# A change to a kernel

A Trainium2 kernel in raw Bass. Each change is traced through the code before it is run; then its result is given, and at the end why.

## The inputs

From the reference program:

~~~python
D_MODEL = 1024
BATCH = 1
SEQ = 256
DEPTH = 2
GRID_W = 64
CHUNK = 128
EPS = 1e-6
MIX_WIDTH = D_MODEL
RET_HEADS = 8
RET_DH = (MIX_WIDTH // 2) // RET_HEADS
RET_WIDTH = RET_HEADS * RET_DH
ROPE_BASE = 10000.0
NA_HEADS = 8
NA_DH = (MIX_WIDTH // 2) // NA_HEADS
NA_WIDTH = NA_HEADS * NA_DH
NA_WIN_R = 8
NA_WIN_C = 16
NA_QBLK = 16
AB_IN_DIM = 4 * RET_WIDTH + 3 * NA_WIDTH
SSD_INNER = 2 * D_MODEL
SSD_HEADDIM = 64
SSD_HEADS = SSD_INNER // SSD_HEADDIM
SSD_GROUPS = 4
SSD_HPG = SSD_HEADS // SSD_GROUPS
SSD_STATE = 128
SSD_CONV = 5
SSD_XBC = SSD_INNER + 2 * SSD_GROUPS * SSD_STATE
SSD_IN_DIM = SSD_INNER + SSD_XBC + 2 * SSD_HEADS
FFN_DIM = 2816
FFN_CONV = 3
N_EVEN = (DEPTH + 1) // 2
N_ODD = DEPTH // 2
DEPTH_2 = 1
HEAD_DIM = 64
MOBA_HEADS = 8
NSA_HEADS = 8
NSA_GROUPS = 2
NSA_HPG = NSA_HEADS // NSA_GROUPS
N_HEADS_TOTAL = MOBA_HEADS + NSA_HEADS
MOBA_WIDTH = MOBA_HEADS * HEAD_DIM
NSA_WIDTH = NSA_HEADS * HEAD_DIM
NSA_KV_WIDTH = NSA_GROUPS * HEAD_DIM
def setup_inputs(seed=0):
    out = dict(first_inputs(seed))
    for name, value in second_inputs(seed + 1).items():
        if name != "x":
            out[name + "_2"] = value
    return out
def setup_inputs(seed=0):
    import zlib
    import numpy as np
    out = dict(_drawn_inputs(seed))
    spreads = {}
    factors = {'c_conv_b': 3.436,
     'norm_w_2': 5.67,
     'q_norm_a_2': 8.0,
     'k_norm_a_2': 8.0,
     'q_norm_b_2': 8.0,
     'k_norm_cmp_2': 8.0,
     'k_norm_sel_2': 8.0,
     'k_norm_win_2': 8.0,
     'cmp_pos_k_2': 8.0,
     'cmp_w1_k_2': 4.325,
     'cmp_w2_k_2': 4.534,
     'cmp_pos_v_2': 8.0,
     'rel_bias_2': 3.754}
    for name, (base, spread) in spreads.items():
        noise = np.random.default_rng([zlib.crc32(name.encode()), seed]).standard_normal(out[name].shape)
        drawn = base * np.exp(spread * noise) if base else spread * noise
        out[name] = jnp.asarray(drawn.astype(out[name].dtype))
    for name, factor in factors.items():
        out[name] = (out[name] * factor).astype(out[name].dtype)
    return out
~~~

## The kernel

This version passes the check below. Parts that the changes do not touch are left out, as marked.

~~~python
from contextlib import ExitStack
import numpy as np
import concourse.bass as bass
from concourse import mybir
ALU = mybir.AluOpType
ACT = mybir.ActivationFunctionType
F32 = mybir.dt.float32
F32R = mybir.dt.float32r
AXX = mybir.AxisListType.X
P = 128
S = 256
NT = S // P
D = 1024
KD = D // P
# ... lines 15 to 27 left out
NRAW, NHI, NLO = 4, 3, 3
# ... lines 29 to 38 left out
    def done(self, family, key=0, by=1):
        s = self.sem(family)
        self.count[family] += by
        assert (family, key) not in self.marks or by == 16, (family, key)
        self.marks[(family, key)] = self.count[family]
        return s, by
    def at(self, family, key=0):
        s = self.sem(family)
        if self.known is None:
            return s, max(1, self.marks.get((family, key), 1))
        return s, self.known[(family, key)]
# ... lines 50 to 54 left out
def shape_constants():
    i = np.arange(P)
    ident = np.eye(P)
# ... lines 58 to 70 left out
    nm = np.where((kc[None] >= c0) & (kc[None] < c0 + 16), 0.0, NEG)
# ... lines 72 to 79 left out
    at, n = {}, 0
    for name, a in parts:
        at[name] = (n, n + a.shape[1])
# ... lines 83 to 112 left out
def build(nc, I, out, known):
    ctx = ExitStack()
    with ctx:
        C = Counts(nc, ctx, known)
        done, at = C.done, C.at
        def sb(name, shape, dt=F32):
            return ctx.enter_context(nc.sbuf_tensor(name, shape, dt))
        PS = ctx.enter_context(nc.psum_tensor("PS", [P, 8, 512], F32))
        x = sb("x", [P, NT, D])
        hn = sb("hn", [P, NT, D])
        Th = sb("Th", [P, 16, S], F32R)
        Tl = sb("Tl", [P, 16, S], F32R)
# ... lines 125 to 151 left out
        ident = cc("ident")
        def col(name, j=0):
            c = col_at[name] + j
            return cols[:, c:c + 1]
        slots, slot_no = [], {}
# ... lines 157 to 224 left out
        for a, nm in enumerate(("GA", "GB")):
            for n in range(2):
                tm((nm, n), w2, GM + D * a + 512 * n)
        for nm, w in (("YA", I["w_branch_a_2"][0]), ("YB", I["w_branch_b_2"][0])):
# ... lines 229 to 236 left out
        hi_of = lambda n: whi[split_no[n] % NHI]
        lo_of = lambda n: wlo[split_no[n] % NLO]
        def split_at(n, step):
            return split[min(split_no[n] + step, len(split) - 1)]
        def view(a, *shape):
            n = int(np.prod(shape))
            v = A[:, a:a + n]
            if len(shape) == 2:
                v = v.rearrange("p (a b) -> p a b", a=shape[0])
            elif len(shape) == 3:
                v = v.rearrange("p (a b c) -> p a b c", a=shape[0], b=shape[1])
            return v
        rqk = [view(1024 * i, NT, 512) for i in range(2)]
        nabias = view(0, NH, 6 * GW)
        rv, rg, nv = (view(3072 + 1024 * i, NT, 512) for i in range(3))
# ... lines 252 to 300 left out
        kcT = view(13952, 32)
        w2c = view(13984, 2, 2, DH)
        gb = view(14240, NT, 24)
        gbr = gpost[0:24, 512:768]
        cpr = view(14288, NT, P)
        cpt = view(14544, NT, P)
# ... lines 307 to 312 stand in the diff
        negs = A[0:16, 7552:7936]
        relb = A[0:32, 7936:7952]
        t5r = A[0:16, 13600:13984]
        chain = {}
        def link(eng, name, ins):
# ... lines 318 to 324 stand in the diff
            return at("w_lo_v" if n in by_vector else "w_lo", n)
        def xbc_bank(g, j):
            return (3, 2, 2 if g else 1)[j]
        sums_before, kept_before = {}, {}
        for g in range(SG):
            b = slot_no[(("bc", g + 1), 0)] if g + 1 < SG else slot_no[("mo1", 0)]
# ... lines 331 to 335 left out
        def norm_bank(l):
            return 0 if l in (2, 4) else 4
# ... lines 338 to 346 left out
        def _(sp):
# ... lines 348 to 377 left out
            for n, (parts, width) in enumerate(slots):
# ... lines 379 to 386 left out
                if n == slot_no[("nv", 0)]:
                    sp.wait_ge(*at("na_rows"))
                    sp.wait_ge(*at("turned", ("rk", 3)))
# ... lines 390 to 397 left out
                if n >= NRAW:
                    sp.wait_ge(*(at("w_used", n - NRAW) if n - NRAW in whole else low(n - NRAW)))
                    if n == NRAW:
                        sp.wait_ge(*low_half(0))
# ... lines 402 to 412 left out
        def _(pool):
# ... lines 414 to 419 left out
            for n, (parts, width) in enumerate(slots):
# ... lines 421 to 427 left out
                if n >= NLO:
                    pool.wait_ge(*at("w_used", split_at(n, -NLO)))
                step = min(512, width // 2)
                for c in range(0 if n else width // 2, width, step):
# ... lines 432 to 434 left out
                    i = nc.gpsimd.tensor_tensor(lo_of(n)[:, c:e], raw[n % NRAW][:, c:e],
                                                hi_of(n)[:, c:e].bitcast(F32), ALU.subtract)
                    if n in halved and e == width // 2:
# ... lines 438 to 440 left out
        def _(pe):
            mm = nc.tensor.matmul
            def three(o, wh, wl, ah, al, first, last, moving_w):
                if moving_w:
                    mm(o, ah, wh, start=first, stop=False)
                    mm(o, ah, wl, start=False, stop=False)
                    return mm(o, al, wh, start=False, stop=last)
                mm(o, wh, ah, start=first, stop=False)
                mm(o, wh, al, start=False, stop=False)
                return mm(o, wl, ah, start=False, stop=last)
            def slot_tm(name, b0, kt0, first, last, ncol=512, nk=4, fresh=None, f0=None, mid=None, mid_at=None):
                n = slot_no[name]
                pe.wait_ge(*(low_half(n) if n in halved else low(n)))
                h, l = hi_of(n), lo_of(n)
                for k in range(nk):
                    if n in halved and k == nk // 2:
                        pe.wait_ge(*low(n))
                    if mid and k == (mid_at or nk // 2):
                        mid()
                    if fresh:
                        pe.wait_ge(*at("T_lo", (fresh, (kt0 % KD if f0 is None else f0) + k)))
                    for t in range(NT):
                        i = three(PS[:, b0 + t, 0:ncol], h[:, k * ncol:(k + 1) * ncol], l[:, k * ncol:(k + 1) * ncol],
                                  Th[:, kt0 + k, t * P:(t + 1) * P], Tl[:, kt0 + k, t * P:(t + 1) * P],
                                  first and k == 0, last and k == nk - 1, True)
                i.then_inc(*done("w_used", n))
            def block_tm(name, b0, fresh=None):
                slot_tm((name, 0), b0, 0, True, False, fresh=fresh)
                slot_tm((name, 1), b0, 4, False, True, fresh=fresh)
# ... lines 470 to 481 stand in the diff
                        i = three(PS[:, b, m * S:(m + 1) * S], h[:, c:c + P], l[:, c:c + P], Th[:, k, :], Tl[:, k, :],
                                  k == 0, k == KD - 1, False)
                if 1 in halves:
                    i.then_inc(*done("w_used", n))
            def slot_dn(name, ah, al, first, b0=4, mid=None, halves=(0, 1)):
                n = slot_no[name]
                if 0 in halves:
                    pe.wait_ge(*low(n))
                h, l = hi_of(n), lo_of(n)
                order = [(k, t, hf) for k in halves for t in range(NT) for hf in range(2)]
                for j, (k, t, hf) in enumerate(order):
                    if mid and j == 4:
                        mid()
                    c = k * D + hf * 512
                    i = three(PS[:, b0 + 2 * t + hf, :], h[:, c:c + 512], l[:, c:c + 512], ah(k, t), al(k, t),
                              first and k == 0, False, True)
                if 1 in halves:
                    i.then_inc(*done("w_used", n))
            def last_two(names, acts, ready, b0=4, mid=None, by_tile=None):
                ns = [slot_no[name] for name in names]
                for t in range(NT):
                    for s, n in enumerate(ns):
                        if t == 0:
                            pe.wait_ge(*low(n))
# ... lines 506 to 509 left out
                        h, l = hi_of(n), lo_of(n)
                        ah, al = acts[s]
                        for hf in range(2):
                            if mid and (t, s, hf) == (0, 0, 1):
                                mid()
                            for k in range(2):
                                c = k * D + hf * 512
                                i = three(PS[:, b0 + 2 * t + hf, :], h[:, c:c + 512], l[:, c:c + 512], ah(k, t), al(k, t),
# ... lines 518 to 520 left out
                        if t == NT - 1:
                            i.then_inc(*done("w_used", n))
            def tr(o, src, idn):
                return nc.tensor.transpose(o, src, idn)
            def to_T(name, src, nk, b0, k0=0):
                for k in range(k0, nk):
                    for t in range(NT):
                        i = tr(PS[:, b0 + k // 2, (k % 2) * S + t * P:(k % 2) * S + (t + 1) * P],
                               src[:, t, k * P:(k + 1) * P], ident)
                    i.then_inc(*done("turned", (name, k)))
            def warm(bank, n):
                for _ in range(n):
# ... lines 533 to 549 stand in the diff
                for k in range(KD):
                    if k % 4 == 0:
                        pe.wait_ge(*at("n_hn", (l, t, k // 4)))
                    i = tr(PS[:, norm_bank(l) + k // 2, (k % 2) * S + t * P:(k % 2) * S + (t + 1) * P],
                           hn[:, t, k * P:(k + 1) * P], ident)
                    if k % 2:
                        i.then_inc(*done("turned", (("n", l, t), k)))
            def first_block():
                tile_T(4, 0)
                for t in range(NT):
                    for hf in range(2):
                        n = slot_no[("qa", hf)]
                        if t == 0:
                            pe.wait_ge(*(low_half(n) if hf else low(n)))
                        h, w = hi_of(n), lo_of(n)
                        for k in range(4):
                            if (t, hf, k) == (0, 1, 2):
                                pe.wait_ge(*low(n))
                            if (t, hf, k) == (0, 1, 3):
                                tile_T(4, 1)
                            kk = 4 * hf + k
                            pe.wait_ge(*at("T_lo", (("n", 4, t), kk)))
                            i = three(PS[:, 4 + t, :], h[:, k * 512:(k + 1) * 512], w[:, k * 512:(k + 1) * 512],
# ... lines 573 to 578 stand in the diff
                for t in range(NT):
                    if t == 0:
                        pe.wait_ge(*low(nz))
                    h, w = hi_of(nz), lo_of(nz)
                    for k in range(4):
                        pe.wait_ge(*at("T_lo", (("n", 2, t), k)))
                        i = three(PS[:, 4 + t, :], h[:, k * 512:(k + 1) * 512], w[:, k * 512:(k + 1) * 512],
                                  Th[:, k, t * P:(t + 1) * P], Tl[:, k, t * P:(t + 1) * P], k == 0, False, True)
                    if t:
                        i.then_inc(*done("w_used", nz))
                    else:
                        pe.wait_ge(*low(nd))
                        pe.wait_ge(*at("x", (1, 1, 1)))
                    h, w = hi_of(nd), lo_of(nd)
                    for k in range(KD):
                        if (t, k) == (0, 6):
                            tile_T(2, 1)
                        pe.wait_ge(*at("T_lo", (("n", 2, t), k)))
                        i = three(PS[0:64, 6, t * P:(t + 1) * P], h[:, 64 * k:64 * k + 64], w[:, 64 * k:64 * k + 64],
                                  Th[:, k, t * P:(t + 1) * P], Tl[:, k, t * P:(t + 1) * P], k == 0, k == KD - 1, False)
                i.then_inc(*done("w_used", nd))
            def out_slot(name, j, kt, fresh, mid=None, halves=(0, 1)):
                pe.wait_ge(*at("T_lo", fresh))
                slot_dn((name, j), lambda k, t: Th[:, kt + k, t * P:(t + 1) * P],
                        lambda k, t: Tl[:, kt + k, t * P:(t + 1) * P], j == 0, 0, mid, halves)
            def out_last(name, n, kts, fresh=(), mid=None, by_tile=None):
                tiles = lambda T, kt: lambda k, t: T[:, kt + k, t * P:(t + 1) * P]
                last_two([(name, n - 2), (name, n - 1)], [(tiles(Th, kt), tiles(Tl, kt)) for kt in kts],
                         [("T_lo", f) for f in fresh], 0, mid, by_tile)
            def ffn(l):
                for i in range(FI + 1):
# ... lines 610 to 619 stand in the diff
                            pe.wait_ge(*at("f_alo", (l, j)))
                            slot_dn(("D", l, j), tiles(aTh, j % 2), tiles(aTl, j % 2), j == 0)
                pair = (FI - 2, FI - 1)
                last_two([("D", l, j) for j in pair], [(tiles(aTh, j % 2), tiles(aTl, j % 2)) for j in pair],
                         [("f_alo", (l, j)) for j in pair])
            pe.wait_ge(*at("load_ident"))
            pe.wait_ge(*at("load_mix0"))
            tr(PS[:, 0, 0:8], rowm, ident[0:8, 0:8]).then_inc(*done("mix0_T"))
            norm_T(0)
            pe.wait_ge(*at("mix0_col"))
            block_tm("rq", 0, ("n", 0))
            block_tm("rk", 2)
            pe.wait_ge(*at("lg"))
            pe.wait_ge(*at("load_rows"))
            for r in range(NR):
                i = tr(PS[:, 4 + r // 4, (r % 4) * P:(r % 4 + 1) * P], rowb[:, r, :], ident)
            i = tr(PS[:, 6, 0:8], rowb[0:8, NR, :], ident[0:8, 0:8])
# ... lines 637 to 639 left out
            pe.wait_ge(*read(("rq", 1)))
            block_tm("rv", 0)
            pe.wait_ge(*at("cols_act"))
            pe.wait_ge(*at("cols"))
            for a, nm in enumerate(("rq", "rk")):
                pe.wait_ge(*at("rope", (nm, 1)))
                to_T(nm, rqk[a], 4, 4 + 2 * a)
            pe.wait_ge(*read(("rk", 1)))
            slot_fm(("nq", 0), 2)
            pe.wait_ge(*at("rT", ("rq", 1)))
            pe.wait_ge(*at("rT", ("rk", 1)))
# ... lines 651 to 659 left out
            def ret_out(h):
                pe.wait_ge(*at("r_m", h))
                if h == 0:
                    pe.wait_ge(*read(("rv", 1)))
                for t in range(NT):
                    for s in range(NT):
                        a = (1 - s) * S + t * P
                        i = mm(PS[:, 6 + t, h * DH:(h + 1) * DH], msc[h % 2][:, a:a + P],
                               rv[:, s, h * DH:(h + 1) * DH], start=s == 0, stop=s == NT - 1)
                i.then_inc(*done("r_pv", h))
            for p in range(NH // 2):
                ret_scores(p)
                if p < 2:
                    slot_fm(("nq", 1), 3, halves=(p,))
                else:
                    if p == 2:
                        pe.wait_ge(*read(("rv", 1)))
                    slot_fm(("nk", 0), 0, halves=(p - 2,))
                ret_out(2 * p)
                ret_out(2 * p + 1)
            slot_fm(("nk", 1), 1)
            pe.wait_ge(*read(("nq", 1)))
            block_tm("rg", 2)
            def pairs(tag, heads, causal, hook):
                n = len(heads) // 2
                def turn(i):
# ... lines 686 to 688 left out
                    for t in range(NT):
                        for c in range(t + 1 if causal else NT):
                            o = tr(PS[:, 6, (2 * t + c) * P:(2 * t + c + 1) * P], sc[i % 2][:, t, c * P:(c + 1) * P], ident)
# ... lines 692 to 729 left out
            def na_value(hf):
                if hf == 0:
                    pe.wait_ge(*read(("nk", 1)))
                slot_tm(("nv", hf), 0, 4 * hf, hf == 0, hf == 1, mid=turn_ret if hf else None, mid_at=2)
# ... lines 734 to 736 left out
            def mo_first():
                pe.wait_ge(*read(("nv", 1)))
                pe.wait_ge(*at("T_lo", ("y0a", 3)))
# ... lines 740 to 744 left out
            pe.wait_ge(*read(("nk", 1)))
            pe.wait_ge(*at("gn_c", 1))
            pairs("na", [operands(h, nqT, nkT, h // 2, lambda c, h=h: nv[:, c, h * DH:(h + 1) * DH]) for h in range(NH)], False,
                  keyed({(0, "a"): (lambda: na_value(0),), (0, "b"): (lambda: na_value(1),), (1, "a"): (mo_first,),
                         (2, "a"): (lambda: out_slot("mo0", 1, 10, ("y0a", 3), halves=(0,)),),
# ... lines 750 to 756 stand in the diff
                if g == SG:
                    ssd_out(j, mid)
                elif j == 0:
                    if g >= 1:
                        pe.wait_ge(*at("c_cnv", (g - 1, 1)))
                    slot_fm((("bc", g), 0), xbc_bank(g, 2), mid=mid)
                elif j == 1:
                    if g >= 1:
                        pe.wait_ge(*at("c_cnv", (g - 1, 0)))
                    slot_fm((("xs", g), 0), 3, mid=mid)
                elif j == 2:
                    if g >= 1:
                        pe.wait_ge(*at("c_cnv", (g, 2)))
                    slot_fm((("xs", g), 1), 2, mid=mid)
                elif j == 3:
                    if g >= 2:
                        pe.wait_ge(*read((("z", g - 1), 1)))
                    slot_tm((("z", g), 0), 0, 0, True, False, mid=mid, mid_at=3)
                else:
                    slot_tm((("z", g), 1), 0, 4, False, True, mid=mid)
            def ssd_out(j, mid=None):
# ... lines 778 to 781 left out
                out_slot("mo1", j, (8 + 2 * j) % 16, (("y", j // 2), 2 * (j % 2) + 1), mid)
# ... lines 783 to 785 left out
            def last_turn(c):
                pe.wait_ge(*at("s_yl", c))
                for k in range(4):
                    i = tr(PS[:, 7 - c, k * P:(k + 1) * P], hn[:, c, 512 + k * P:512 + (k + 1) * P], ident)
                i.then_inc(*done("turned", ("yl", c)))
            def ssd(g):
                last = g == SG - 1
                def turned_x():
                    pe.wait_ge(*at("cv", (g, 1)))
                    pe.wait_ge(*(at("s_m", (g - 1, 3)) if g else read((("z", 0), 1))))
                    for t in range(NT):
                        for j in range(4):
                            i = tr(PS[:, 4 + t, j * P:(j + 1) * P], cvb[:, j, t * P:(t + 1) * P], ident)
# ... lines 799 to 807 left out
                for c in range(NT):
                    tr(PS[:, 6, c * P:(c + 1) * P], bct[g % 2][:, 0, c * P:(c + 1) * P], ident)
# ... lines 810 to 826 left out
                ssd_slot(g + 1, 2, mid=(lambda: ssd_turn(g - 1)) if g else None)
# ... lines 828 to 835 left out
                def tile_diag(c):
                    if g and not c:
                        pe.wait_ge(*at("T_lo", (("y", g - 1), 3)))
# ... lines 839 to 844 left out
                if last:
                    ssd_slot(g + 1, 5, mid=lambda: last_turn(0))
# ... lines 847 to 859 left out
            for t in range(NT):
                i = tr(PS[:, 7, S + 64 * t:S + 64 * t + 64], dtr[:, t * P:(t + 1) * P], ident[0:64, 0:64])
            i.then_inc(*done("dt_T"))
            ssd_slot(0, 1)
            ssd_slot(0, 2)
            slot_tm((("z", 0), 1), 4, 4, False, True, mid=run_sums)
# ... lines 866 to 872 stand in the diff
            def head_T(nm, a, b0):
                pe.wait_ge(*read((nm, 1)))
                to_T(nm, hn[:, :, 512 * (a % 2):512 * (a % 2) + 512], 4, b0)
            pe.wait_ge(*read(("qa", 1)))
            block_tm("va", 0)
            head_T("qa", 0, 4)
# ... lines 879 to 884 left out
            pe.wait_ge(*low(n))
            for k in range(KD):
                i = three(PS[0:24, 0, 0:S], hi_of(n)[:, 24 * k:24 * k + 24], lo_of(n)[:, 24 * k:24 * k + 24],
                          Th[:, k, :], Tl[:, k, :], k == 0, k == KD - 1, False)
            i.then_inc(*done("w_used", n))
            pe.wait_ge(*at("hT", (0, 1)))
            pe.wait_ge(*at("hT", (1, 1)))
            def gates_T():
                pe.wait_ge(*at("gb_row"))
                for t in range(NT):
                    i = tr(PS[:, 0, 256 + 24 * t:256 + 24 * t + 24], gbr[:, t * P:(t + 1) * P], ident[0:24, 0:24])
                i.then_inc(*done("gb_T"))
            def cmp_hidden(a, j):
# ... lines 898 to 907 left out
                i.then_inc(*done("w_used", n))
# ... lines 909 to 925 left out
            def cmp_keys_T():
                pe.wait_ge(*at("c_kn"))
                tr(PS[:, 1, 0:32], kcm[0:32, 0, :], ident[0:32, 0:32]).then_inc(*done("c_kt"))
# ... lines 929 to 938 left out
            def cmp_turn():
                pe.wait_ge(*at("c_p"))
                for t in range(NT):
                    i = tr(PS[:, 0, t * P:(t + 1) * P], cpr[:, t, :], ident)
# ... lines 943 to 959 left out
            def branch_a(n):
                pe.wait_ge(*(read((("GB", 1), 1)) if n else at("T_lo", ("y2a", 3))))
# ... lines 962 to 973 left out
            G = lambda nm, n, hf: lambda: gate(nm, n, hf)
# ... lines 975 to 1000 left out
        def _(act):
            nxt = [0]
            def high(upto):
                while nxt[0] <= min(upto, NS - 1):
                    n = nxt[0]
                    if n in whole:
                        nxt[0] += 1
                        continue
                    parts, width = slots[n]
                    act.wait_ge(*at(f"w_raw{n % NRAW}", n))
                    if n >= NHI:
                        act.wait_ge(*at("w_used", split_at(n, -NHI)))
                    hf = width // 2
                    act.activation(hi_of(n)[:, 0:hf], raw[n % NRAW][:, 0:hf], ACT.Copy).then_inc(*done("w_hi_half", n))
                    act.activation(hi_of(n)[:, hf:width], raw[n % NRAW][:, hf:width], ACT.Copy).then_inc(*done("w_hi", n))
                    nxt[0] += 1
            def high_part(n, hf):
                assert nxt[0] == n or hf == 0
                nxt[0] = n
                half = slots[n][1] // 2
                if hf == 0:
                    act.wait_ge(*at(f"w_raw{n % NRAW}", n))
                    act.wait_ge(*at("w_used", split_at(n, -NHI)))
                act.activation(hi_of(n)[:, hf * half:(hf + 1) * half], raw[n % NRAW][:, hf * half:(hf + 1) * half], ACT.Copy)\
                    .then_inc(*done(("w_hi_half", "w_hi")[hf], n))
                nxt[0] += hf
            def used(name, ahead=True):
                n = slot_no[name]
                high(split_at(n, 2))
                act.wait_ge(*at("w_used", n))
                if ahead:
                    high(split_at(n, 3))
            def sqrt_of(key, o, i, width):
                act.activation(o, i, ACT.Sqrt, scale=1.0 / width, bias=eps[0:o.shape[0], 0:1]).then_inc(*done("root", key))
            def T_hi(name, nk, kt0, b0, gains, k0=0):
                for k in range(k0, nk):
                    if k % 2 == 0:
                        act.wait_ge(*at("turned", (name, k + 1)))
                    src = PS[:, b0 + k // 2, (k % 2) * S:(k % 2 + 1) * S]
                    g = gains(k)
                    act.activation(Th[:, kt0 + k, :], src, ACT.Identity, scale=1.0 if g is None else g)\
                        .then_inc(*done("T_hi", (name, k)))
            def norm(l, gain):
                act.wait_ge(*at("eps"))
                act.activation(st[:, 157:158], eps[:, 0:1], ACT.Sqrt)
                for t in range(NT):
# ... lines 1047 to 1050 left out
                    if t == 1:
                        high(0)
                act.wait_ge(*at("mix0_T"))
                act.activation(cols[:, col_at["mix0"]:col_at["mix0"] + 8], PS[:, 0, 0:8], ACT.Copy)\
                    .then_inc(*done("mix0_col"))
                act.wait_ge(*at("mix0_col"))
                T_hi(("n", l), KD, 0, norm_bank(l), lambda k: col(gain, k))
            def post_norm(l, last, gain, b0=4):
                n = slot_no[last]
                def squares(t, hf):
                    act.wait_ge(*(at("w_used", n) if (t, hf) == (1, 1) else at("sum", (n, t, hf))))
# ... lines 1062 to 1071 left out
                def normed(t):
                    for hf in range(2):
                        act.wait_ge(*at("x", (l, t, hf)))
                        c = 16 + 2 * t + hf
                        act.activation(hn[:, t, 512 * hf:512 * hf + 512], x[:, t, 512 * hf:512 * hf + 512], ACT.Square, scale=RD,
                                       accum_out=st[:, c:c + 1]).then_inc(*done("n_ss", (l + 1, t, hf)))
                    act.wait_ge(*at("n_eps", (l + 1, t)))
                    act.wait_ge(*at("n_ss", (l + 1, t, 1)))
                    act.activation(st[:, 2 + t:3 + t], st[:, 17 + 2 * t:18 + 2 * t], ACT.Sqrt, bias=st[:, 20 + t:21 + t])\
                        .then_inc(*done("root", ("n", l + 1, t)))
                def tile_hi(t, k0=0, k1=KD):
                    for k in range(k0, k1):
                        if k % 2 == 0:
                            act.wait_ge(*at("turned", (("n", l + 1, t), k + 1)))
                        a = (k % 2) * S + t * P
                        act.activation(Th[:, k, t * P:(t + 1) * P], PS[:, norm_bank(l + 1) + k // 2, a:a + P], ACT.Identity,
                                       scale=col(gain, k)).then_inc(*done("T_hi", (("n", l + 1, t), k)))
                act.activation(st[:, 157:158], eps[:, 0:1], ACT.Sqrt)
                high(n + 1)
                squares(0, 0)
                squares(0, 1)
                root_post(0)
                normed(0)
                if l + 1 == 2:
                    high(n + 2)
                if l + 1 == 4:
# ... lines 1098 to 1117 stand in the diff
            def t5_rows(j):
                act.wait_ge(*at("t5_src"))
                act.dma_start(toe[32 * j:32 * j + 32, :], bc(t5s, 0, 32)).then_inc(*done("t5_out", 0, 16))
            def ffn(l):
                for i in range(FI + 1):
                    if l == 0 and 1 <= i <= 4:
# ... lines 1124 to 1130 stand in the diff
                            j = (0, 1, 22, 23)[q] + 2 * i
                            act.activation(fac[i % 2][:, q, :],
                                           PS[:, 2 * (i % 2) + q // 2, (q % 2) * S:(q % 2 + 1) * S], ACT.Identity,
                                           scale=col(f"fw{l}1", j), bias=col(f"fb{l}", j)).then_inc(*done("f_ctr", (l, i, q)))
                        act.wait_ge(*at("f_cg", (l, i)))
                        act.activation(fac[i % 2][:, 0:2, :], fac[i % 2][:, 0:2, :], ACT.Gelu_apprx_tanh)\
                            .then_inc(*done("f_gelu", (l, i)))
                        if i >= 2:
                            act.wait_ge(*at("w_used", slot_no[("D", l, i - 2)]))
                        act.wait_ge(*at("f_prod", (l, i)))
                        act.activation(aTh[:, i % 2, :, :], fpr[i % 2][:, :, :], ACT.Copy).then_inc(*done("f_ahi", (l, i)))
                        high(slot_no[("V", l, i)] + 3)
            act.dma_start(cst[:, 0:P], I["const_table"][:, 0:P]).then_inc(*done("load_ident", 0, 16))
            act.dma_start(rowm, I["norm_mix_pre"][0].rearrange("(k p) -> k p", p=P)).then_inc(*done("load_mix0", 0, 16))
            def set_up():
                act.wait_ge(*at("set_up"))
                for b in range((NR + 3) // 4):
                    n = min(4, NR - 4 * b) * P
                    i = act.activation(cols[:, 512 * b:512 * b + n], PS[:, 4 + b, 0:n], ACT.Copy)
# ... lines 1150 to 1161 left out
            high(3)
            high(slot_no[("rk", 0)] + 1)
            softplus("ret", True, 16)
            def copy_block(nm, dst, b0, scale=1.0, func=ACT.Copy):
# ... lines 1166 to 1168 left out
            def copy_fm(nm, j, dst, b0, scale=1.0):
                act.wait_ge(*at("w_used", slot_no[(nm, j)]))
                act.activation(dst[:, 2 * j:2 * j + 2, :], PS[:, b0 + j, :].rearrange("p (a b) -> p a b", a=2),
                               ACT.Copy, scale=scale).then_inc(*done("read_a", (nm, j)))
            used(("rk", 1))
            high(slot_no[("rv", 0)] + 2)
# ... lines 1175 to 1180 left out
            used(("rv", 1))
            copy_block("rv", rv, 0)
            for a, nm in enumerate(("rq", "rk")):
                for j in range(2):
                    act.wait_ge(*at("turned", (nm, 2 * j + 1)))
                    act.activation((rqT, rkT)[a][:, 2 * j:2 * j + 2, :],
                                   PS[:, 4 + 2 * a + j, :].rearrange("p (a b) -> p a b", a=2),
                                   ACT.Copy, scale=(1.0, DH ** -0.5)[a]).then_inc(*done("rT", (nm, j)))
# ... lines 1189 to 1192 left out
            def after_slot(name):
                high(split_at(slot_no[name], 3))
# ... lines 1195 to 1208 left out
            act.wait_ge(*at("w_used", slot_no[("rg", 1)]))
# ... lines 1210 to 1245 left out
            def value_copy():
                act.wait_ge(*at("w_used", slot_no[("nv", 1)]))
# ... lines 1248 to 1260 left out
            def ssd_centre(g, j, ahead=True):
                used(((("xs", g), j) if j < 2 else (("bc", g), 0)), ahead)
                for m in range(2):
                    ch = 4 * g + 2 * j + m if j < 2 else 16 + 4 * m + g
                    act.activation(cvb[:, 2 * j + m, :], PS[:, xbc_bank(g, j), m * S:(m + 1) * S], ACT.Identity,
                                   scale=col("cw2", ch), bias=col("cb", ch)).then_inc(*done("c_ctr", (g, 2 * j + m)))
# ... lines 1267 to 1271 left out
            def ssd(g):
# ... lines 1273 to 1287 left out
                if g:
                    act.wait_ge(*at("w_used", slot_no[(("z", g), 1)]))
# ... lines 1290 to 1334 left out
            def last_hi(c):
# ... lines 1336 to 1339 left out
                i.then_inc(*done("T_hi", ("yl", c)))
# ... lines 1341 to 1348 left out
            act.activation(dtr, PS[0:64, 6, 0:S], ACT.Copy).then_inc(*done("dt_row"))
# ... lines 1350 to 1360 left out
            act.activation(csum, PS[0:32, 7, :], ACT.Copy).then_inc(*done("csum"))
# ... lines 1362 to 1364 left out
            act.wait_ge(*at("w_used", slot_no[(("z", 0), 1)]))
# ... lines 1366 to 1380 left out
            def head_squares(nm, b0):
                act.wait_ge(*at("w_used", slot_no[(nm, 1)]))
                for t in range(NT):
                    if t == 0 and nm != "qa":
                        act.wait_ge(*at("q_ss", {"ka": "qa", "qb": "ka", "ksv": "qb"}[nm]))
                    act.activation(sqb[:, t, :], PS[:, b0 + t, :], ACT.Square).then_inc(*done("q_sq", (nm, t)))
                if nm == "ksv":
                    for t in range(NT):
                        v = PS[:, b0 + t, :].rearrange("p (w c d) -> p w c d", w=2, c=2)[:, :, 1, :]
                        act.activation(vsw[:, t, :, :], v, ACT.Copy).then_inc(*done("vsw", t))
# ... lines 1391 to 1412 left out
            def cmp_part(a):
                act.wait_ge(*at("w_used", slot_no[("w1" + "kv"[a], 1)]))
                act.activation(part[:, a, :], PS[:, 1 - a, 0:256], ACT.Copy).then_inc(*done("c_part", a))
# ... lines 1416 to 1425 left out
            def block_done(nm, dst, scale=1.0, func=ACT.Silu):
                act.wait_ge(*at("w_used", slot_no[(nm, 1)]))
# ... lines 1428 to 1440 left out
            def cmp_turned():
                act.wait_ge(*at("c_pt"))
                act.activation(cpt[:, :, :], PS[:, 0, 0:S].rearrange("p (a b) -> p a b", a=2), ACT.Copy).then_inc(*done("c_pte"))
# ... lines 1444 to 1450 left out
            pairs("att", 12, True, keyed({
                (0, "b"): (lambda: head_T("qb", 2, qbT, (qn + 7, qn + 7), 2),),
                (1, "b"): (lambda: head_squares("ksv", 2),),
                (2, "x"): (lambda: head_root("ksv"), lambda: high_part(slot_no[("za", 0)], 0)),
                (2, "a"): (lambda: next_tb(0), lambda: high_part(slot_no[("za", 0)], 1)),
                (2, "m"): (lambda: cmp_part(0),),
                (2, "b"): (lambda: head_T("ksv", 3, kswT, (qn + 3, qn + 4), 2), lambda: cmp_part(1), lambda: high(slot_no[("za", 1)])),
                (3, "a"): (lambda: next_tb(4), lambda: high(slot_no[("zb", 0)])), (3, "m"): (lambda: cmp_gelu(0), U(("za", 0))),
# ... lines 1459 to 1463 left out
                (8, "b"): (lambda: T_hi("y2a", 4, 8, 0, lambda k: None),),
                (9, "m"): (U((("GB", 1), 0)),), (10, "m"): (lambda: gates("GB", 1), U((("GB", 1), 1))),
                (11, "b"): (U((("YA", 0), 0)),)}))
            T_hi("y2b", 4, 12, 4, lambda k: None)
            after_slot((("YA", 1), 0))
            after_slot((("YB", 0), 0))
            T_hi("mrg0", 4, 0, 6, lambda k: None)
            after_slot((("YB", 1), 0))
            T_hi("mrg1", 4, 4, 4, lambda k: None)
            used(("fo", 3))
        @block.vector
        def _(dve):
            tt, ts, stt3 = nc.vector.tensor_tensor, nc.vector.tensor_scalar, nc.vector.scalar_tensor_tensor
            lk = lambda ins: link(dve, "dve", ins)
            def T_lo(name, nk, kt0, b0, gains, k0=0):
                for k in range(k0, nk):
                    if k % 2 == 0:
                        dve.wait_ge(*at("T_hi", (name, k + 1)))
                    src = PS[:, b0 + k // 2, (k % 2) * S:(k % 2 + 1) * S]
                    g = gains(k)
                    stt3(out=Tl[:, kt0 + k, :], in0=src, scalar=1.0 if g is None else g,
                         in1=Th[:, kt0 + k, :].bitcast(F32), op0=ALU.mult, op1=ALU.subtract)\
                        .then_inc(*done("T_lo", (name, k)))
            def weights_low(n):
                dve.wait_ge(*at("w_hi", n))
                if n >= NLO:
                    dve.wait_ge(*at("w_used", split_at(n, -NLO)))
                tt(lo_of(n)[:, :], raw[n % NRAW][:, :], hi_of(n)[:, :].bitcast(F32), ALU.subtract)\
                    .then_inc(*done("w_lo_v", n))
            def norm(l, gain):
                for t in range(NT):
                    dve.wait_ge(*at("root", ("n", l, t)))
                    lk(nc.vector.reciprocal(st[:, t:t + 1], st[:, 2 + t:3 + t]))
                    ts(hn[:, t, :], x[:, t, :], st[:, t:t + 1], None, ALU.mult).then_inc(*done("n_hn", (l, t)))
                dve.wait_ge(*at("w_hi_half", 0))
                h = slots[0][1] // 2
                tt(wlo[0][:, 0:h], raw[0][:, 0:h], whi[0][:, 0:h].bitcast(F32), ALU.subtract).then_inc(*done("w_lo_v", 0))
                T_lo(("n", l), KD, 0, norm_bank(l), lambda k: col(gain, k))
            def post_norm(l, gain, b0=4):
# ... lines 1503 to 1514 stand in the diff
                    for hf in range(2):
# ... lines 1516 to 1522 stand in the diff
                        if k % 2 == 0:
                            dve.wait_ge(*at("T_hi", (("n", l + 1, t), k + 1)))
                        a = (k % 2) * S + t * P
                        stt3(out=Tl[:, k, t * P:(t + 1) * P], in0=PS[:, norm_bank(l + 1) + k // 2, a:a + P], scalar=col(gain, k),
                             in1=Th[:, k, t * P:(t + 1) * P].bitcast(F32), op0=ALU.mult, op1=ALU.subtract)\
                            .then_inc(*done("T_lo", (("n", l + 1, t), k)))
                def normed(t):
                    dve.wait_ge(*at("n_ss", (l + 1, t, 0)))
                    ts(st[:, 20 + t:21 + t], st[:, 16 + 2 * t:17 + 2 * t], EPS, None, ALU.add).then_inc(*done("n_eps", (l + 1, t)))
                    dve.wait_ge(*at("root", ("n", l + 1, t)))
                    lk(nc.vector.reciprocal(st[:, t:t + 1], st[:, 2 + t:3 + t]))
                    for hf in range(2):
                        ts(hn[:, t, 512 * hf:512 * hf + 512], x[:, t, 512 * hf:512 * hf + 512], st[:, t:t + 1], None, ALU.mult)\
                            .then_inc(*done("n_hn", (l + 1, t, hf)))
                dve.wait_ge(*at("load_gpost", l))
# ... lines 1538 to 1547 stand in the diff
                return stt3(out=dst[:, a:a + n], in0=src[:, b:b + n], scalar=ws, in1=dst[:, a:a + n], op0=ALU.mult, op1=ALU.add)
            def ffn(l):
                for i in range(FI):
                    p = i % 2
                    bank = lambda q: PS[:, 2 * p + q // 2, (q % 2) * S:(q % 2 + 1) * S]
                    j = lambda q: (0, 1, 22, 23)[q] + 2 * i
                    for hv in range(2):
                        dve.wait_ge(*at("f_ctr", (l, i, 2 * hv + 1)))
                        for q in (2 * hv, 2 * hv + 1):
                            o = taps(fac[p][:, q, :], bank(q), col(f"fw{l}0", j(q)), -1)
                        lk(o)
                        for q in (2 * hv, 2 * hv + 1):
                            o = taps(fac[p][:, q, :], bank(q), col(f"fw{l}2", j(q)), 1)
# ... lines 1561 to 1567 left out
                    if i >= 2:
                        dve.wait_ge(*at("w_used", slot_no[("D", l, i - 2)]))
# ... lines 1570 to 1572 left out
                    elif i == FI - 2:
# ... lines 1574 to 1600 left out
            def rope(nm, a, b0):
                dve.wait_ge(*at("w_used", slot_no[(nm, 1)]))
# ... lines 1603 to 1615 left out
            rope("rq", 0, 0)
# ... lines 1617 to 1762 left out
            def last_lo(c):
                dve.wait_ge(*at("T_hi", ("yl", c)))
# ... lines 1765 to 1767 left out
                i.then_inc(*done("T_lo", ("yl", c)))
# ... lines 1769 to 1850 left out
            def head_scale(nm, a, b0):
                dve.wait_ge(*at("root", ("q", nm)))
                lk(nc.vector.reciprocal(st[:, 136:152], st[:, 120:136]))
                if a >= 2:
                    dve.wait_ge(*at("turned", (("qa", "ka")[a - 2], 3)))
# ... lines 1856 to 1880 left out
            def cmp_windows():
                dve.wait_ge(*at("w_used", slot_no[("kv", 0)]))
# ... lines 1883 to 1937 left out
            def branch_a(n):
                dve.wait_ge(*at("w_used", slot_no[(("YA", n), 0)]))
# ... lines 1940 to 1982 left out
            for n in range(2):
                dve.wait_ge(*at("w_used", slot_no[(("YB", n), 0)]))
# ... lines 1985 to 1994 left out
            for t in range(NT):
                for hf in range(2):
                    n = slot_no[("fo", 3)]
                    dve.wait_ge(*(at("w_used", n) if (t, hf) == (1, 1) else at("sum", (n, t, hf))))
# ... lines 1999 to 2025 left out
~~~

## The check

Each version is built for the chip and then run in the instruction-level simulator with its race detector on. The run must end, and the outputs must be finite and agree with the reference within bounds. A version can fail by a data race, a semaphore race, a deadlock, NaN or inf, wrong values, a read of memory that it has not written, or a refusal by the build. The simulator fills memory that was never written with NaN and refuses most reads of bytes that still belong to an earlier tile.

## Change 1, to the kernel above

~~~diff
--- before.py
+++ after.py
@@ -307,6 +307,7 @@
         sg = {("GA", 0): view(0, NT, 512), ("GB", 0): view(1024, NT, 512), ("GA", 1): view(3072, NT, 512), ("GB", 1): sqb}
         fac = [view(1024 * i, 4, S) for i in range(2)]
         fpr = [view(2048 + 512 * i, 2, S) for i in range(2)]
+        fg0 = view(4096, NT, S)
         rowb = view(6144, NR + 1, P)
         rowm = A[0:8, 7040:7168]
         oneh = A[0:32, 7168:7552]
@@ -318,7 +319,7 @@
             chain[name] = chain.get(name, 0) + 1
             ins.then_inc(*done(name + "_chain", chain[name]))
             eng.wait_ge(*at(name + "_chain", chain[name]))
-        halved = {slot_no[(nm, hf)] for nm in ("rq", "rk", "rv") for hf in range(2)} | {slot_no[("qa", 1)]}
+        halved = {slot_no[(nm, hf)] for nm in ("rq", "rk", "rv") for hf in range(2)} | {slot_no[("qa", 1)], slot_no[("V", 0, 0)], slot_no[("V", 1, 0)]}
         def low_half(n):
             return at("w_lo_half", n) if n else at("w_lo_v", 0)
         def low(n):
@@ -470,12 +471,14 @@
             def slot_fm(name, b, fresh=None, mid=None, halves=(0, 1)):
                 n = slot_no[name]
                 if 0 in halves:
-                    pe.wait_ge(*low(n))
+                    pe.wait_ge(*(low_half(n) if n in halved else low(n)))
                 h, l = hi_of(n), lo_of(n)
                 for m in halves:
                     if mid and m == 1:
                         mid()
                     for k in range(KD):
+                        if n in halved and m == 0 and k == KD // 2:
+                            pe.wait_ge(*low(n))
                         if fresh and m == 0:
                             pe.wait_ge(*at("T_lo", (fresh, k)))
                         c = k * 256 + m * P
@@ -533,17 +536,12 @@
                     mm(PS[:, bank, :], ident, cst[:, 0:512], start=True, stop=True)
             def norm_T(l):
                 for t in range(NT):
-                    if l == 0:
-                        pe.wait_ge(*at("n_hn", (l, t)))
+                    pe.wait_ge(*at("n_hn", (l, t)))
                     for k in range(KD):
-                        if l and k % 4 == 0:
-                            pe.wait_ge(*at("n_hn", (l, t, k // 4)))
                         i = tr(PS[:, norm_bank(l) + k // 2, (k % 2) * S + t * P:(k % 2) * S + (t + 1) * P],
                                hn[:, t, k * P:(k + 1) * P], ident)
                         if t == NT - 1:
                             i.then_inc(*done("turned", (("n", l), k)))
-                    if l and t == 0:
-                        warm(4 - norm_bank(l), 3)
             def tile_T(l, t):
                 if t:
                     pe.wait_ge(*at("T_lo", (("n", l, 0), KD - 1)))
@@ -573,6 +571,27 @@
                                       Th[:, kk, t * P:(t + 1) * P], Tl[:, kk, t * P:(t + 1) * P], kk == 0, kk == 7, True)
                         if t:
                             i.then_inc(*done("w_used", n))
+            def first_gate(l):
+                r = 2 * l + 1
+                n = slot_no[("G", l, 0)]
+                tile_T(r, 0)
+                warm(0, 1)
+                pe.wait_ge(*low(n))
+                h, w = hi_of(n), lo_of(n)
+                for t in range(NT):
+                    for k in range(KD):
+                        if (t, k) == (0, 4):
+                            tile_T(r, 1)
+                        pe.wait_ge(*at("T_lo", (("n", r, t), k)))
+                        i = three(PS[:, 2 + t, 0:S], h[:, k * S:(k + 1) * S], w[:, k * S:(k + 1) * S],
+                                  Th[:, k, t * P:(t + 1) * P], Tl[:, k, t * P:(t + 1) * P], k == 0, k == KD - 1, True)
+                    i.then_inc(*(done("w_used", n) if t else done("f_g0", l)))
+            def gate_T(l):
+                for m in range(2):
+                    for t in range(NT):
+                        pe.wait_ge(*at("f_g0c", (l, t)))
+                        i = tr(PS[:, 0, m * S + t * P:m * S + (t + 1) * P], fg0[:, t, m * P:(m + 1) * P], ident)
+                i.then_inc(*done("f_g0T", l))
             def first_ssd():
                 tile_T(2, 0)
                 nz, nd = slot_no[(("z", 0), 0)], slot_no[("dt", 0)]
@@ -610,10 +629,13 @@
                     if i < FI:
                         if i >= 2:
                             pe.wait_ge(*at("f_conv", (l, i - 2)))
-                        slot_fm(("G", l, i), 2 * (i % 2), ("n", 2 * l + 1) if i == 0 else None)
+                        if i == 1:
+                            pe.wait_ge(*at("f_g0c", (l, 1)))
                         if i == 0:
-                            pe.wait_ge(*at("T_lo", (("n", 2 * l + 1), KD - 1)))
-                        slot_fm(("V", l, i), 2 * (i % 2) + 1)
+                            first_gate(l)
+                        else:
+                            slot_fm(("G", l, i), 2 * (i % 2))
+                        slot_fm(("V", l, i), 2 * (i % 2) + 1, mid=(lambda: gate_T(l)) if i == 0 else None)
                     tiles = lambda T, p: lambda k, t: T[:, p, k, t * P:(t + 1) * P]
                     for j in ffn_down(i):
                         if j < FI - 2:
@@ -750,7 +772,6 @@
                          (3, "a"): (lambda: out_slot("mo0", 1, 10, ("y0a", 3), halves=(1,)),),
                          (3, "b"): (lambda: turn_na(0),)}))
             out_last("mo0", 4, (12, 14), [("y0b", 1), ("y0b", 3)], mid=lambda: turn_na(2))
-            norm_T(1)
             ffn(0)
             first_ssd()
             def ssd_slot(g, j, mid=None):
@@ -866,7 +887,6 @@
             for g in range(SG):
                 ssd(g)
             out_last("mo1", 8, (4, 6), by_tile=[("T_lo", ("yl", 0)), ("T_lo", ("yl", 1))])
-            norm_T(3)
             ffn(1)
             first_block()
             block_tm("ka", 2)
@@ -1098,20 +1118,14 @@
                     high_part(n + 2, 0)
                 squares(1, 0)
                 squares(1, 1)
-                if l + 1 in (2, 4):
-                    tile_hi(0, 0, 4)
+                tile_hi(0, 0, 4)
                 root_post(1)
-                if l + 1 in (2, 4):
-                    tile_hi(0, 4)
-                    if l + 1 == 4:
-                        high_part(n + 2, 1)
-                    normed(1)
-                    high(n + 3)
-                    tile_hi(1)
-                    return
+                tile_hi(0, 4)
+                if l + 1 == 4:
+                    high_part(n + 2, 1)
                 normed(1)
-                high(n + 2)
-                T_hi(("n", l + 1), KD, 0, norm_bank(l + 1), lambda k: col(gain, k))
+                high(n + 2 if l + 1 in (1, 3) else n + 3)
+                tile_hi(1)
             def load_gpost(l):
                 src = (I["norm_mix_post"], I["norm_ffn_post"])[l % 2][l // 2:l // 2 + 1, :]
                 act.dma_start(gpost[:, :], src.to_broadcast([P, D])).then_inc(*done("load_gpost", l, 16))
@@ -1124,7 +1138,13 @@
                         t5_rows(i - 1)
                     if i < FI:
                         for q in range(4):
-                            if q % 2 == 0:
+                            if (i, q) == (0, 0):
+                                for t in range(NT):
+                                    act.wait_ge(*(at("w_used", slot_no[("G", l, 0)]) if t else at("f_g0", l)))
+                                    act.activation(fg0[:, t, :], PS[:, 2 + t, 0:S], ACT.Copy).then_inc(*done("f_g0c", (l, t)))
+                                high(split_at(slot_no[("G", l, 0)], 3))
+                                act.wait_ge(*at("f_g0T", l))
+                            elif q % 2 == 0:
                                 used(("GV"[q // 2], l, i))
                             if q == 0 and i >= 2:
                                 act.wait_ge(*at("f_prod", (l, i - 2)))
@@ -1503,12 +1523,11 @@
                 def product(t, hf):
                     dve.wait_ge(*at("p_ss", (l, t, hf)))
                     return tt(hn[:, t, 512 * hf:512 * hf + 512], PS[:, b0 + 2 * t + hf, :], gpost[:, 512 * hf:512 * hf + 512], ALU.mult)
-                tiles = l + 1 in (2, 4)
                 def post(t):
                     product(t, 0)
                     ts(st[:, 8 + t:9 + t], st[:, 4 + 2 * t:5 + 2 * t], EPS, None, ALU.add).then_inc(*done("p_eps", (l, t)))
                     lk(product(t, 1))
-                    if tiles and t:
+                    if t:
                         tile_lo(0, 0, 4)
                     dve.wait_ge(*at("root", ("p", l, t)))
                     lk(nc.vector.reciprocal(st[:, 14 + t:15 + t], st[:, 10 + t:11 + t]))
@@ -1516,7 +1535,7 @@
                         xv = x[:, t, 512 * hf:512 * hf + 512]
                         stt3(out=xv, in0=hn[:, t, 512 * hf:512 * hf + 512], scalar=st[:, 14 + t:15 + t], in1=xv,
                              op0=ALU.mult, op1=ALU.add).then_inc(*done("x", (l, t, hf)))
-                    if tiles and t:
+                    if t:
                         tile_lo(0, 4)
                 def tile_lo(t, k0=0, k1=KD):
                     for k in range(k0, k1):
@@ -1538,10 +1557,7 @@
                 for t in range(NT):
                     post(t)
                     normed(t)
-                if tiles:
-                    tile_lo(1)
-                else:
-                    T_lo(("n", l + 1), KD, 0, norm_bank(l + 1), lambda k: col(gain, k))
+                tile_lo(1)
             def taps(dst, src, ws, shift):
                 n = S - abs(shift)
                 a, b = (-shift, 0) if shift < 0 else (0, shift)
~~~

### Trace

**Step 1, inventory.**
- Views: `fg0 = view(4096, NT, S)`, columns 4096 to 4608 of `A`, fp32.
- `halved` gains `("V",0,0)` and `("V",1,0)`.
- `slot_fm`: half wait at the start, full wait at m=0, k=4.
- `norm_T`: branches for l≠0 go. `tile_T` also serves l=1 and 3.
- `first_gate`: `tile_T`, `warm(0,1)`, gate sums token-major in banks 2 and 3, increments `f_g0` and `w_used`.
- `gate_T`: waits `f_g0c`, writes bank 0, increments `f_g0T`.
- `ffn` on PE: first gate replaced, `mid` in V, wait at i=1. `norm_T(1)` and `norm_T(3)` removed.
- ACT and DVE `post_norm`: per-tile path for every l. ACT `ffn`: copies to `fg0`, then `f_g0T`.

**Step 2, the halved slot.** Is `w_lo_half` given for V, and does it cover k=0..3? `slot_fm` uses `c = k * 256 + m * P`, so the width is 2048 and the half is 1024. For m=0, k=3 the operand is columns 768:896, below 1024. k=4 starts at 1024, and `if n in halved and m == 0 and k == KD // 2: pe.wait_ge(*low(n))` stands before it. On pool `step` is 512, so the second trip has e=1024, meeting `e == width // 2`. The m=1 pass follows the full wait. Membership of V in `by_vector` or `whole` lies in omitted lines; no printed line puts it there.

**Step 3, banks 4 to 7 under `tile_T(1,0)` and `tile_T(3,0)`.** The branch output sums use b0=0, banks 0 to 3, and `norm_bank` gives 4 for l=1 and 3. Tile 0 waits `n_hn (l,0,0)` and `(l,0,1)`. The last earlier use before l=3 is `last_turn` in banks 7 and 6, whose readers are covered by `T_lo ("yl",c)`, waited in `out_last`. Before l=1, `out_last` waits `("y0b",3)`. Tile 1 writes the other 128 columns of each S block in the same banks while ACT or DVE might read tile 0; `pe.wait_ge(*at("T_lo", (("n", l, 0), KD - 1)))` stands first, and each T_lo follows its T_hi. While tile 1 is being turned, `turned` comes on odd k, exactly when PE leaves that bank. No collision.

**Step 4, overwriting Th and Tl.** Before l=3, `out_last("mo1", 8, (4, 6))` reads Th[:,4..7], and `tile_hi(0)` writes the same tiles. It waits `turned (("n",3,0),k+1)`, from a transpose behind those matmuls on PE. The Trainium skill (TensorE page) states that matmuls complete in program order, so the reads are finished. For l=1 the reads are at 12 to 15.

**Step 5, banks 0 to 3 in `first_gate`.** Can `warm(0, 1)` destroy a live sum? Bank 0 holds (t,hf)=(0,0). It follows `n_hn (r,0,1)`, which follows DVE's `product(0,0)` and `product(0,1)`, each behind its `p_ss`. Bank 0 is dead. Next, (t,k)=(0,0) writes bank 2, the sum of (1,0). Its guard is `T_lo (("n",r,0),0)`. DVE in `post(1)` does `product(1,0)`, `lk(product(1,1))`, then `tile_lo(0, 0, 4)`. The chained wait puts both products before that T_lo, and each product waited for ACT's square. Banks 2 and 3 are both free. V then writes bank 1, sum (0,1), also consumed before `n_hn (r,0,1)`.

**Step 6, does `post_norm` cycle?** For l=0 with n the last branch slot:
- ACT: squares(0,*), root, normed(0), squares(1,*), `tile_hi(0,0,4)`, root_post(1), `tile_hi(0,4)`, normed(1), `high(n+2)`, `tile_hi(1)`.
- DVE: post(0), normed(0), products of 1, `tile_lo(0,0,4)`, root wait, x, `tile_lo(0,4)`, normed(1), `tile_lo(1)`.
- PE: tile 0, warm, low(G0), four k steps, tile 1.

`tile_hi(0)` needs only tile 0, issued before PE waits on weights. G0 is n+1, split by `high(n + 1)` at the start. Slot n+2 is V0; it needs w_used(n-1), given inside `last_two`. Root ("p",l,1) needs nothing from the second half of `tile_lo`. PE's tile 1 needs `T_lo` k=7 and `n_hn (r,1,*)`, both ahead of ACT's `high(n+2)` in data terms. No cycle. For l=1 and 3 the expression gives `high(n + 3)` as before, `high_part(n + 2, 1)` still under l+1==4.

**Step 7, gate arithmetic.** `three(..., True)` runs `mm(o, ah, wh)`: 128 tokens stationary, 256 weight columns moving, output [128,256] in one bank. k*S equals the slot's k*256. The stop falls at k=7, and the tile 1 transposes inserted at k=4 are in banks 4 to 7, so bank 2's group is not cleared. The fg0 block [:, t, m*P:(m+1)*P] turned into `m*S + t*P` is feature-major, m in halves, tokens in order. ACT reads q=0,1 at bank 0, columns (q%2)*S: a match. fp32 source, fp32 `ident`, output in PSUM: legal.

**Step 8, first trip on ACT and PE.** t=0: waits f_g0, copies bank 2 while PE fills bank 3. t=1: waits w_used(G0), copies bank 3 while PE fills bank 1. `high(split_at(G0,3))` needs w_used(G0), already seen. Then ACT waits `f_g0T`. PE reaches `gate_T` after V's m=0, which needs low(V0), from `high(n+2)`, earlier; `f_g0c` came before ACT's wait. No deadlock. The increment sits on the last transpose, so bank 0 is complete when q=0 reads it, with PE then in bank 1. The q=2 branch still calls `used` for V.

**Step 9, later trips.** i=1 writes bank 2; `pe.wait_ge(*at("f_g0c", (l, 1)))` covers both copies, ACT being in order. i=2 waits `f_conv (l,0)`. Down products in banks 4 to 7: could they meet norm reads? `first_gate` with t=1 waits every `T_lo (("n",r,1),k)` to 7, so V, with no `fresh`, and all D slots follow. l=1 repeats with fresh keys; new families each have one incrementing engine.

**Step 10, fg0's bytes.** Printed views on 4096:4608 are `rg` (4096 to 5120). Its values are consumed into the retention output, waited as `("y0a",3)` before the mo0 slots, well before ffn(0). `fac` and `fpr` end at 3072. Both t blocks are written before `gate_T` reads them. SSD views of this region, any prefetch into it, and any unseen wait on the removed `(("n",1),k)` keys are in omitted lines; printed ones have all been moved.

**Step 11, forecast.** No printed line leads to a failure. The riskiest new access is the first write of bank 2 over the tile 1 sum, closed by `lk(product(t, 1))` ahead of `tile_lo(0, 0, 4)` with the `T_lo` wait. The remaining doubt is the unseen use of columns 4096 to 4608. A pass is expected.

Verdict before the run: it passes the check (chance of passing: 83 in 100).

### Result

The version passed the check. It also gave the right result on a Trainium2 chip.

## Why change 1 passed

A near version failed with a data race:

~~~text
PsumBankConflict: PSUM bank conflict (core 0): Activation READ(PS) and the earlier PE WRITE(PS) both use PSUM bank 2, partitions 0-31, and nothing orders them: the earlier instruction is PE instruction #772 and engine Activation is only synchronized with PE instructions through #754.
Prior Instruction I-2378 :  PE Matmult out=[dt.float32@PS_set+1280:[[4096, 128], [1, 256]]] in=[dt.float32r@whi0_set+1280:[[2048, 128], [1, 256]], dt.float32r@Tl_set+1408:[[4096, 128], [1, 128]]] start_tensor_calc=False stop_tensor_calc=False tile_size=(128, 128) tile_position=(0, 0) 
[cut]
~~~

From that version to this one:

~~~diff
--- before.py
+++ after.py
@@ -584,5 +584,5 @@
                             tile_T(r, 1)
                         pe.wait_ge(*at("T_lo", (("n", r, t), k)))
-                        i = three(PS[:, 2, t * S:(t + 1) * S], h[:, k * S:(k + 1) * S], w[:, k * S:(k + 1) * S],
+                        i = three(PS[:, 2 + t, 0:S], h[:, k * S:(k + 1) * S], w[:, k * S:(k + 1) * S],
                                   Th[:, k, t * P:(t + 1) * P], Tl[:, k, t * P:(t + 1) * P], k == 0, k == KD - 1, True)
                     i.then_inc(*(done("w_used", n) if t else done("f_g0", l)))
@@ -1142,5 +1142,5 @@
                                 for t in range(NT):
                                     act.wait_ge(*(at("w_used", slot_no[("G", l, 0)]) if t else at("f_g0", l)))
-                                    act.activation(fg0[:, t, :], PS[:, 2, t * S:(t + 1) * S], ACT.Copy).then_inc(*done("f_g0c", (l, t)))
+                                    act.activation(fg0[:, t, :], PS[:, 2 + t, 0:S], ACT.Copy).then_inc(*done("f_g0c", (l, t)))
                                 high(split_at(slot_no[("G", l, 0)], 3))
                                 act.wait_ge(*at("f_g0T", l))
~~~

The sharpest risk is ACT's early copy of token block 0 into `fg0` while PE is still summing block 1. `f_g0` orders ACT only behind block 0; block 1's matmuls carry no wait on `f_g0c`.

Here `PS[:, 2 + t, 0:S]` puts block 0 in bank 2 and block 1 in bank 3. ACT therefore reads bank 2 while PE writes bank 3, and it reads bank 3 only after `w_used`, when PE goes on to bank 1. PE's later return to bank 2 follows `f_g0c` for `(l, 1)`.

The near version used `PS[:, 2, t * S:(t + 1) * S]`. Its message names a PE write at offset 1280 = 2·512 + 256, which is block 1 in bank 2, with `Tl_set+1408` = 5·256 + 128, which is k=5, t=1. It was unordered against an ACT read of bank 2. The ACT instruction is not printed in full; it is likely the block 0 copy.

The columns were disjoint, but the rule, stated by the message and the PSUM page, is per bank and 32-partition quadrant. That page reports errors and wrong reads on trn2 for such pairs. The near version on a chip: not run.

The trace in hindsight. The forecast was right. Step 8 decided it: it puts ACT's copy of bank 2 beside PE's filling of bank 3, and the copy of bank 3 beside bank 1. The first of these is exactly the separation the near version lacked. Step 11 ranks the overwrite of the old tile 1 sum as riskiest; the near run points to the copy beside the next block instead. Steps 2, 6 and 10 rested partly on left-out lines: V's membership of `by_vector` or `whole`, the slot order that makes G0 n+1 and V0 n+2, and unseen users of columns 4096 to 4608 or of the removed keys. The passing run leaves no fault there under the check.

To carry over. When a change lets ScalarE read one part of a matmul result before TensorE finishes the next part, and nothing orders the next part's matmuls behind that read, check that the two parts lie in different PSUM banks (or quadrants); disjoint columns of one bank do not suffice.
